# A change to a kernel

A Trainium2 kernel in raw Bass for eight cores. Each change is traced through the code before it is run; then its result is given, and at the end why.

## The inputs

From the reference program:

~~~python
D_MODEL = 1024
BATCH = 1
SEQ = 512
DEPTH = 1
DEC_BATCH = 1
DEC_SEQ = 32
PAST_LEN = 1024
CHUNK = 64
EPS = 1e-6
H_A = 8
Q_LORA = 384
KV_LORA = 256
NOPE = 64
ROPE = 32
V_A = 64
ROPE_THETA = 10000.0
Q_BLOCK = 128
MLA_SCALE = (NOPE + ROPE) ** -0.5
H_B = 8
DH_B = 64
BAND_PREV = 8
BAND = (BAND_PREV + 1) * CHUNK
WINDOW_B = BAND_PREV * CHUNK
REL_CLIP = 256
BAND_SCALE = DH_B ** -0.5
PEER_HEADS = 8
N_KEYS = 128
N_EXPERTS = N_KEYS * N_KEYS
D_KEY = 256
TOPK = 16
PEER_BLOCK = 128
PLE_DIM = 256
IN_SPLITS = (Q_LORA, KV_LORA, ROPE, H_B * DH_B, H_B * DH_B, H_B * DH_B, D_MODEL, D_MODEL)
IN_COLS = sum(IN_SPLITS)
kernel_name = "hybrid_mla_band_peer_stream_step"
_drawn_inputs = setup_inputs
def setup_inputs(seed: int = 0) -> dict:
    key = jax.random.key(seed)
    ks = iter(jax.random.split(key, 40))
    nrm = lambda shape, s=1.0: jax.random.normal(next(ks), shape, jnp.float32) * s
    gain = lambda shape: 1.0 + nrm(shape, 0.05)
    wb = min(WINDOW_B, PAST_LEN)
    return {
        "x_prompt": nrm((BATCH, SEQ, D_MODEL)),
        "x_sample": nrm((DEC_BATCH, DEC_SEQ, D_MODEL)),
        "cache_latent": nrm((DEPTH, DEC_BATCH, PAST_LEN, KV_LORA)),
        "cache_krope": nrm((DEPTH, DEC_BATCH, PAST_LEN, ROPE)),
        "cache_band_k": nrm((DEPTH, DEC_BATCH, wb, H_B, DH_B)),
        "cache_band_v": nrm((DEPTH, DEC_BATCH, wb, H_B, DH_B)),
        "p_prompt": nrm((DEPTH, BATCH, SEQ, PLE_DIM)),
        "p_sample": nrm((DEPTH, DEC_BATCH, DEC_SEQ, PLE_DIM)),
        "g_mix": gain((DEPTH, D_MODEL)),
        "w_in": nrm((DEPTH, D_MODEL, IN_COLS), D_MODEL ** -0.5),
        "g_q_lora": gain((DEPTH, Q_LORA)),
        "g_kv_lora": gain((DEPTH, KV_LORA)),
        "w_uq": nrm((DEPTH, Q_LORA, H_A * (NOPE + ROPE)), Q_LORA ** -0.5),
        "w_uk": nrm((DEPTH, KV_LORA, H_A, NOPE), KV_LORA ** -0.5),
        "w_uv": nrm((DEPTH, KV_LORA, H_A, V_A), KV_LORA ** -0.5),
        "rel_bias": nrm((DEPTH, H_B, 2 * REL_CLIP + 1), 0.1),
        "w_a_proj": nrm((DEPTH, H_A * V_A, D_MODEL), (H_A * V_A) ** -0.5),
        "w_b_proj": nrm((DEPTH, H_B * DH_B, D_MODEL), (H_B * DH_B) ** -0.5),
        "w_out": nrm((DEPTH, D_MODEL, D_MODEL), D_MODEL ** -0.5),
        "g_ffn": gain((DEPTH, D_MODEL)),
        "w_query": nrm((DEPTH, D_MODEL, PEER_HEADS * D_KEY), D_MODEL ** -0.5),
        "sub_keys": nrm((DEPTH, PEER_HEADS, 2, N_KEYS, D_KEY // 2), (D_KEY // 2) ** -0.5),
        "expert_u": nrm((DEPTH, N_EXPERTS, D_MODEL), D_MODEL ** -0.5),
        "expert_v": nrm((DEPTH, N_EXPERTS, D_MODEL), 0.5),
        "g_ple": gain((DEPTH, D_MODEL)),
        "w_ple_gate": nrm((DEPTH, D_MODEL, D_MODEL), D_MODEL ** -0.5),
        "w_ple_proj": nrm((DEPTH, PLE_DIM, D_MODEL), PLE_DIM ** -0.5),
        "g_final": gain((D_MODEL,)),
    }
def setup_inputs(seed=0):
    import zlib
    import numpy as np
    out = dict(_drawn_inputs(seed))
    spreads = {}
    factors = {'g_q_lora': 4.268, 'rel_bias': 3.13, 'g_ple': 6.317}
    for name, (base, spread) in spreads.items():
        noise = np.random.default_rng([zlib.crc32(name.encode()), seed]).standard_normal(out[name].shape)
        drawn = base * np.exp(spread * noise) if base else spread * noise
        out[name] = __import__('jax').numpy.asarray(drawn.astype(out[name].dtype))
    for name, factor in factors.items():
        out[name] = (out[name] * factor).astype(out[name].dtype)
    return out
~~~

## The kernel

This version passes the check below. Parts that the changes do not touch are left out, as marked.

~~~python
from contextlib import ExitStack
import numpy as np
import concourse.bass as bass
from concourse import mybir
F32 = mybir.dt.float32
F32R = mybir.dt.float32r
U32 = mybir.dt.uint32
ALU = mybir.AluOpType
ACT = mybir.ActivationFunctionType
AXX = mybir.AxisListType.X
AXXY = mybir.AxisListType.XY
CORES = 8
P = 128
D = 1024
KD = D // P
SEQ, SAMP, PAST = 512, 32, 1024
T = SEQ + SAMP
H2 = T // 2
CH = SEQ // CORES
OS = SAMP // CORES
R = CH + OS
OWN = SEQ - CH
QL, KVL, NOPE, ROPE = 384, 256, 64, 32
HEADS, PAIRS = 8, 4
NQ, NC = QL // P, KVL // P
LATW = KVL + 2 * ROPE
LATU = KVL + ROPE
LATQ = LATU // 4
MLA_SCALE = float(NOPE + ROPE) ** -0.5
BAND_SCALE = 0.125
WIN = 512
BANDK = WIN + SAMP
MLAK = PAST + SAMP
MLA3 = MLAK // 3
SR = HEADS * OS
NEG = -1e30
REMOVED = -3e38
EPS = 1e-6
TT = 5
KB = PAST // P + 1
NK = 128
TOPK = 16
BUFS = 6
SLOTS, SLOT = 5, 4096
C_IDENT, C_ONES, C_IOTA, C_PAIR, C_PAIRS, C_EPS, C_END = 0, 128, 256, 272, 400, 404, 405
G_MIX, G_Q, G_PLE, G_FFN, G_END = 0, 8, 11, 19, 27
PANELS = [("latent", 1), ("bk", 3), ("cq", 2), ("gate0", 4), ("up", 0), ("gate1", 1), ("bq", 2), ("gate2", 4), ("gate3", 1),
          ("bv", 0), ("mla_cache", 2), ("uv_bias", 4), ("band_cache", 3), ("a_proj", 1), ("b_proj", 0), ("out0", 2),
          ("out1", 4), ("query0", 1), ("query1", 3), ("query2", 0), ("query3", 2), ("ple0", 4)]
SLOT_OF = dict(PANELS)
X_SLOTS = [("up", 0), ("up", 2 * T), ("up", 4 * T), ("latent", KD * LATU)]
USED = {"latent": [("lat_out", 5), ("squared", KD)], "cq": [("cq_out", 1)], "gate0": [("gate_out", 1)], "up": [("qlat_out", 4)],
# ... lines 53 to 56 left out
UNITS = PAIRS + 1
SAMPLE_UNIT = 3
HALF = D // 2
ROUTE_PARTS = 16
EXP_PART = 10
SAMPLE_STEPS = 9
def picks_of(u):
    return SR * TOPK // P if u == SAMPLE_UNIT else TOPK
def pair_of(u):
    return u if u < SAMPLE_UNIT else u - 1
def schedule():
    items = [(u, k) for u in range(UNITS) for k in range(picks_of(u))]
    beside = [[] for _ in items]
    for at, names in [(0, "query_copy 2"), (2, "score 2"), (3, "repeat 1, repeat_copy 1"), (6, "score_copy 2, query 3"),
                      (9, "query_copy 3"), (16, "score 3"), (18, "score_copy 3"), (20, "value 0"), (22, "value_copy 0"),
                      (26, "score 4"), (28, "score_copy 4")]:
        for name in names.split(", "):
            what, u = name.split()
            beside[at].append((what, int(u)))
    for u, first, end in ((1, 0, 8), (2, 9, 19), (3, 19, 30), (4, 31, 42)):
        for j in range(ROUTE_PARTS):
            beside[first + j * (end - first) // ROUTE_PARTS].append(("part", u, j))
    first = items.index((SAMPLE_UNIT + 1, 0))
    for j, k in enumerate((1, 2, 4, 5, 7, 9, 11, 12, 13)):
        beside[first + k].append(("sample", j))
    def both(what, j):
        return [(what, j), (what + "_copy", j)]
    steps = both("query", 0) + [("rows", 0)] + both("score", 0) + [("norm", 0)] + both("repeat", 0)
    for j in range(ROUTE_PARTS):
        steps += {4: [("norm_sum", 0), ("norm_copy", 0)], 7: [("norm_inverse", 0)]}.get(j, []) + [("part", 0, j)]
    steps += both("query", 1) + both("score", 1) + [("query", 2)]
    for item, others in zip(items, beside):
        steps += [("pick",) + item] + others
    return steps
def rows_of(t):
    return P if t < TT - 1 else SAMP
def accumulate(nc, out, pairs):
    n = len(pairs)
    for j, (lhs, rhs) in enumerate(pairs):
        last = nc.tensor.matmul(out, lhs, rhs, start=j == 0, stop=j == n - 1)
    return last
def layer(nc, d):
    with ExitStack() as outer:
        named = {}
        def S(name):
            if name not in named:
                named[name] = outer.enter_context(nc.semaphore(name))
            return named[name]
        def sb(c, name, shape, dtype=F32):
            return c.enter_context(nc.sbuf_tensor(name, shape, dtype))
        ps = outer.enter_context(nc.psum_tensor("banks", [P, 8, 512], F32))
        with ExitStack() as c:
            ring = sb(c, "ring", [P, SLOTS, SLOT])
        ring_low = sb(outer, "ring_low", [P, SLOTS, SLOT], F32R)
# ... lines 111 to 114 left out
        small = sb(outer, "small", [P, 72])
        spare = sb(outer, "spare", [1, 8])
        with ExitStack() as c:
            h_low = sb(c, "h_low", [P, KD, T], F32R)
# ... lines 119 to 134 left out
            with ExitStack() as first:
                lat_high = sb(first, "lat_high", [P, KD, LATU], F32R)
                lat_low = sb(first, "lat_low", [P, KD, LATU], F32R)
            bandK = sb(c, "bandK", [P, PAIRS, T])
# ... lines 139 to 170 left out
        with ExitStack() as c:
# ... lines 172 to 186 left out
            qTS = sb(c, "qTS", [P, 2, HEADS * 36])
            score = sb(c, "score", [P, 2, NK])
            top = sb(c, "top", [P, 2, TOPK])
            at = sb(c, "at", [P, 2, TOPK], U32)
# ... lines 191 to 193 left out
            where = sb(c, "where", [P, TOPK], U32)
            part = sb(c, "part", [P, 2, TOPK], U32)
            partf = sb(c, "partf", [P, 2, TOPK])
            hit = sb(c, "hit", [P, 2, TOPK, TOPK])
# ... lines 198 to 214 left out
        def slot_in(name):
            before = [n for n, s in PANELS[1:] if s == SLOT_OF[name]]
            return S(f"slot_in{SLOT_OF[name]}"), 16 * (before.index(name) + 1)
        def panel(name, k, n, first=0):
            return ring[:, SLOT_OF[name], first:first + k * n].rearrange("p (k n) -> p k n", k=k)
        latw = panel("latent", KD, LATU)
# ... lines 221 to 229 left out
        steps = schedule()
        items = [s[1:] for s in steps if s[0] == "pick"]
        sr = slice(CH, R)
        W_CUT = KD // 2
        def low(name):
            return ring_low[:, SLOT_OF[name], 0:KD * 512].rearrange("p (k n) -> p k n", k=KD)
        def x_of(c):
            return x_in[c // 2][:, c % 2, :]
        def squared(c):
            return square[:, c if c < 2 else 1 + (c - 1) % 3, :]
        B_AT = [(b, slice(j * R, (j + 1) * R)) for b, n in ((2, 4), (3, 2), (4, 2)) for j in range(n)]
        OUT_AT = [(b, slice(j * R, (j + 1) * R)) for b, n in ((6, 4), (7, 2), (0, 1), (1, 1)) for j in range(n)]
        def columns(bank, n, width=R):
            return ps[:, bank, 0:n * width].rearrange("p (m t) -> p m t", m=n)
        def halves(i):
            return slice(i * H2, (i + 1) * H2)
        def unit_rows(j):
            return P if j < PAIRS else SR
        def norm_of(u):
            return small[:, 69:70] if u == SAMPLE_UNIT else small[:, 68:69]
        def routed_rows(u):
            return SR if u == SAMPLE_UNIT else P
        with nc.Block("layer") as block:
            @block.sync
            def _(sp):
                def load(tile, name, sem):
                    sp.dma_start(tile, d[name]).then_inc(S(sem), 16)
                def load_panel(name):
                    before = [n for n, s in PANELS if s == SLOT_OF[name]]
                    if name != before[0]:
                        for sem, value in USED[before[before.index(name) - 1]]:
                            sp.wait_ge(S(sem), value)
                    width = d[name].shape[1]
                    sp.dma_start(ring[:, SLOT_OF[name], 0:width], d[name]).then_inc(slot_in(name)[0], 16)
                load(gain[:, :], "gains", "gain_in")
                latent_rows = d["latent"].rearrange("p (c n) -> p c n", c=KD)
                for i in range(4):
                    sp.dma_start(x_in[i], d["xT"][:, 2 * i:2 * i + 2, :]).then_inc(S(f"x_in{i}"), 16)
                    cut = slice(2 * i, 2 * i + 2)
                    sp.dma_start(latw[:, cut, :], latent_rows[:, cut, 0:LATU]).then_inc(S(f"x_in{i}"), 16)
                load(const[:, :], "consts", "const_in")
                for name in ("bk", "cq", "gate0"):
# ... lines 272 to 321 left out
            def _(pool):
# ... lines 323 to 340 left out
                                            w_high[:, W_CUT:KD, :].bitcast(F32), ALU.subtract).then_inc(S("tail_ready"), 1)
                pool.wait_ge(S("tables_in"), 16 * 3)
                pool.wait_ge(S("bandV_out"), TT)
                nc.gpsimd.tensor_tensor(xgT[:, :, :], xT[:, :, :], gain[:, G_FFN:G_FFN + KD].unsqueeze(2).to_broadcast([P, KD, R]),
                                        ALU.mult).then_inc(S("pool_step"), 1)
                pool.wait_ge(S("hfT_in"), KD)
                nc.gpsimd.memset(qTS[:, :, :], 0.0).then_inc(S("pool_step"), 1)
                nc.gpsimd.tensor_copy(spread[:, :, :].rearrange("p c (a t) -> p c a t", t=OS),
                                      hfT[:, :, CH:R].unsqueeze(2).to_broadcast([P, KD, SR, OS])).then_inc(S("pool_step"), 1)
                for i, (u, k) in enumerate(items):
                    if i >= BUFS:
                        pool.wait_ge(S("expert_used"), i - BUFS + 1)
                    if k == 0:
                        pool.wait_ge(S("idx_ready"), u + 1)
                    which = idxS[:, k:k + 1] if u == SAMPLE_UNIT else idx[:, u, k:k + 1]
                    nc.gpsimd.indirect_dma_start(buf[:, i % BUFS, :], None, d["uv"],
                                                 bass.IndirectOffsetOnAxis(which, 0)).then_inc(S(f"expert_in{i % BUFS}"), 16)
            @block.tensor
            def _(pe):
                def await_panel(name):
                    pe.wait_ge(*slot_in(name))
                def turned(out, tile, n):
                    return nc.tensor.transpose(out, tile, const[0:n, C_IDENT:C_IDENT + n])
                for c in range(KD):
                    pe.wait_ge(S("lat_high_ready"), c // 2 + 1)
                    pe.wait_ge(S("high_ready"), c + 1)
                    for t in range(TT - 1):
                        nc.tensor.matmul(ps[:, 2 + t, 0:LATU], h_high[:, c, t * P:(t + 1) * P], lat_high[:, c, :],
                                         start=c == 0, stop=False)
                    pe.wait_ge(S("low_ready"), c + 1)
                    for t in range(TT - 1):
                        nc.tensor.matmul(ps[:, 2 + t, 0:LATU], h_low[:, c, t * P:(t + 1) * P], lat_high[:, c, :],
                                         start=False, stop=False)
                    pe.wait_ge(S("lat_low_ready"), c // 2 + 1)
                    for t in range(TT - 1):
                        last = nc.tensor.matmul(ps[:, 2 + t, 0:LATU], h_high[:, c, t * P:(t + 1) * P], lat_low[:, c, :],
                                                start=False, stop=c == KD - 1)
                        if c == KD - 1:
                            last.then_inc(S("lat_out"), 1)
                pe.wait_ge(S("tail_ready"), KD)
                for c in range(KD):
                    for a in range(4):
                        last = nc.tensor.matmul(ps[32 * a:32 * a + SAMP, 6, 0:LATQ], h_tail[:, c, SEQ - OWN:T - OWN],
                                                latw[:, c, LATQ * a:LATQ * (a + 1)], start=c == 0, stop=c == KD - 1)
                last.then_inc(S("lat_out"), 1)
                pe.wait_ge(S("const_in"), 16)
                pe.wait_ge(S("squares_added"), KD - 1)
                for j, first, (t0, m) in [(i, 0, (i * P, P)) for i in range(TT - 1)] + [(TT - 1, 32 * a, (SEQ, SAMP)) for a in range(4)]:
                    last = nc.tensor.matmul(ps[first:first + m, 7, 300 + j:301 + j], square[:, 0, t0:t0 + m],
                                            const[:, C_ONES:C_ONES + 1], start=True, stop=True)
                last.then_inc(S("rcol_out"), 1)
                for i in (1, 0):
                    nc.tensor.matmul(ps[:, (0, 7)[i], 0:H2], const[:, C_ONES:C_ONES + P], square[:, 0, halves(i)],
                                     start=True, stop=True).then_inc(S("summed"), 1)
                def two_tiles(bank, at, w, col, rows, start, stop):
                    for n in range(2):
                        last = nc.tensor.matmul(ps[64 * n:64 * n + 64, bank, at], w[:, col + 64 * n:col + 64 * n + 64], rows,
                                                start=start, stop=stop)
                    return last
                def columns_out(bank, w, rows, n, first=0):
                    for m in range(n):
                        for c in range(rows.shape[1]):
                            last = two_tiles(bank, slice(m * R, (m + 1) * R), w[:, c, :], first + m * P, rows[:, c, :],
                                             c == 0, c == rows.shape[1] - 1)
                    return last
                def band_keys(i):
# ... lines 407 to 418 left out
                    for c in range(KD):
                        if i == 0 and c == 0:
                            pe.wait_ge(S("low_ready"), KD + 1)
                        if i == 0 and c == W_CUT:
                            pe.wait_ge(S("tail_ready"), KD + 1)
                        last = nc.tensor.matmul(out, low("bk")[:, c, f], h_high[:, c, t], start=False, stop=c == KD - 1)
                    last.then_inc(S("bandK_out"), 1)
                def gate_columns(i, bank):
                    await_panel(f"gate{i}")
                    columns_out(bank, panel(f"gate{i}", KD, 512), hn, 4).then_inc(S("gate_out"), 1)
                def band_values(t):
                    rows, out = slice(t * P, (t + 1) * P), ps[:, t % 2, :]
                    pe.wait_ge(S("bandV_in"), 4 + max(0, t - 1))
                    if t == 0:
                        pe.wait_ge(S("bandK_in"), 2 * PAIRS)
                        pe.wait_ge(S("high_ready"), KD + 4)
                    for c in range(KD):
                        nc.tensor.matmul(out, h_high[:, c, rows], w_high[:, c, :], start=c == 0, stop=False)
                    for c in range(KD):
                        nc.tensor.matmul(out, h_low[:, c, rows], w_high[:, c, :], start=False, stop=False)
                    for c in range(KD):
                        if t == 0 and c == 0:
                            pe.wait_ge(S("low_ready"), KD + 2)
                        if t == 0 and c == W_CUT:
                            pe.wait_ge(S("tail_ready"), KD + 2)
                        last = nc.tensor.matmul(out, h_high[:, c, rows], low("bv")[:, c, :], start=False, stop=c == KD - 1)
                    last.then_inc(S("bandV_out"), 1)
                def sample_values():
                    await_panel("bv")
                    pe.wait_ge(S("bandK_in"), 2 * PAIRS - 1)
                    w = panel("bv", KD, 512)
                    for c in range(KD):
                        for a in range(4):
                            last = nc.tensor.matmul(ps[32 * a:32 * a + SAMP, 1, 0:P], h_tail[:, c, SEQ - OWN:T - OWN],
                                                    w[:, c, a * P:(a + 1) * P], start=c == 0, stop=c == KD - 1)
                    last.then_inc(S("bandV_out"), 1)
# ... lines 455 to 516 left out
                MLA_BANK = (5, 6, 7, 2)
# ... lines 518 to 543 left out
                def turn_prob(j, bank):
                    for b in range(4):
                        last = turned(ps[:, bank, b * P:(b + 1) * P], prob[:, j, b * P:(b + 1) * P], P)
                    last.then_inc(S("prob_turned"), 1)
# ... lines 548 to 639 left out
                for m in range(KD):
                    for c in range(KD):
                        if m == 0 and c in (0, 4, 6):
                            pe.wait_ge(S("merged"), 1 + max(0, c // 2 - 1))
                        last = two_tiles(*OUT_AT[m], w[m // 4][:, c, :], (m % 4) * P, mergedT[:, c, :], c == 0, c == KD - 1)
                    if m in (3, 5, 6, 7):
                        last.then_inc(S("out_out"), 1)
                def sample_turned(out, tile):
                    return nc.tensor.transpose(out, tile, const[sr, C_IDENT + CH:C_IDENT + R])
                def rows_in(sample):
                    if not sample:
                        pe.wait_ge(S("x_ready"), 4)
                    for c in range(KD // 2):
                        for n in range(2):
                            if sample:
                                out, rows = ps[sr, 4 + n, c * P:(c + 1) * P], xT[:, 4 * n + c, CH:R]
                            else:
                                out, rows = ps[64 * n:64 * n + 64, 0, c * P:(c + 1) * P], xT[:, 4 * n + c, 0:CH]
                            nc.tensor.matmul(out, rows, const[:, C_IDENT:C_IDENT + P], start=c == 0, stop=False)
                def repeat(s):
                    if s:
                        pe.wait_ge(S("rep_in"), 1)
                        pe.wait_ge(S("pool_step"), 10)
                    for c in range(KD):
                        out, ident = ps[:, 4 + c // 4, (c % 4) * P:(c % 4 + 1) * P], const[:, C_IDENT:C_IDENT + P]
                        if s:
                            last = nc.tensor.matmul(out, spread[:, c, :], ident, start=True, stop=True)
                        else:
                            for n in range(2):
                                last = nc.tensor.matmul(out[64 * n:64 * n + 64, :], hfT[:, c, 0:CH], ident, start=True, stop=True)
                    last.then_inc(S("rep_out"), 1)
                def norms():
                    pe.wait_ge(S("x_squared"), 1)
                    for c in range(KD):
                        for n in range(2):
                            nc.tensor.matmul(ps[64 * n:64 * n + 64, 1, 0:1], x_square[:, c, 0:CH], const[:, C_ONES:C_ONES + 1],
                                             start=c == 0, stop=c == KD - 1)
                    for c in range(KD):
                        last = nc.tensor.matmul(ps[:, 1, 4:4 + OS], const[:, C_ONES:C_ONES + P], x_square[:, c, CH:R],
                                                start=c == 0, stop=c == KD - 1)
                    last.then_inc(S("ffn_summed"), 1)
                def query_of(j):
                    await_panel(f"query{j}")
                    w = panel(f"query{j}", KD, 512)
                    if j >= 2:
                        pe.wait_ge(S("qTS_in"), j - 1)
                    for m in range(4):
                        for c in range(KD):
                            if j == 0 and m == 0:
                                pe.wait_ge(S("hfT_in"), c + 1)
                            last = two_tiles(2 + j % 2, slice(m * R, (m + 1) * R), w[:, c, :], m * P, hfT[:, c, :],
                                             c == 0, c == KD - 1)
                    last.then_inc(S("query_out"), 1)
# ... lines 693 to 712 left out
                def value():
                    pe.wait_ge(S("last_in"), 16 * 5)
                    pe.wait_ge(S("ffn_rooted"), 1)
                    for c in range(2):
                        for n in range(2):
                            last = nc.tensor.matmul(ps[64 * n:64 * n + 64, 1, :], pT[:, c, 0:CH], ple_proj[:, c, HALF * n:HALF * (n + 1)],
                                                    start=c == 0, stop=c == 1)
                    last.then_inc(S("ple_value_out"), 1)
# ... lines 721 to 745 left out
                i = 0
                for step in steps:
                    if step[0] == "value":
                        value()
                    elif step[0] == "query":
                        query_of(step[1])
                    elif step[0] == "rows":
                        rows_in(False)
                    elif step[0] == "norm":
                        norms()
                    elif step[0] == "score":
                        scores(step[1])
                    elif step[0] == "repeat":
                        repeat(step[1])
                    elif step[0] == "sample":
                        sample_step(step[1])
                    if step[0] != "pick":
                        continue
                    u, k = step[1:]
                    if u == SAMPLE_UNIT and k == 0:
                        pe.wait_ge(S("rep_in"), 2)
                        rows_in(True)
                    pe.wait_ge(S("diag_ready"), i + 1)
                    for n in range(2):
                        vector = buf[:, i % BUFS, D + HALF * n:D + HALF * (n + 1)]
                        if u == SAMPLE_UNIT:
                            last = nc.tensor.matmul(ps[sr, 4 + n, :], diag[:, i % 4, 0:OS], vector,
                                                    start=False, stop=k == picks_of(u) - 1)
                        else:
                            last = nc.tensor.matmul(ps[64 * n:64 * n + 64, 0, :], diag[:, i % 4, :], vector,
                                                    start=False, stop=i == len(items) - 1)
                    last.then_inc(S("expert_used"), 1)
                    i += 1
                def joined(first, col):
                    pairs = const[:, C_PAIR:C_PAIR + P]
                    accumulate(nc, ps[:, 4, col:col + 1], [(pairs, small[:, first + n:first + n + 1]) for n in range(2)]
                               ).then_inc(S("norm_joined"), 1)
# ... lines 783 to 786 left out
                quarter_of = HALF // 2
                for part in range(2):
                    for i in range(4):
                        if part == 0:
                            pe.wait_ge(S("hpT_in"), i + 1)
                        for c in (i, KD // 2 + i):
                            for n in range(2):
                                last = nc.tensor.matmul(ps[64 * n:64 * n + 64, 2 - part, 0:quarter_of], hpT[:, c, :],
                                                        ple_gate[n][:, c, quarter_of * part:quarter_of * (part + 1)],
                                                        start=c == 0, stop=c == KD - 1)
                        if part == 0 and i == 2:
                            pe.wait_ge(S("ple_squared"), 2)
                            joined(60, 0)
                    last.then_inc(S("ple_out"), 1)
                pe.wait_ge(S("fin_squared"), 2)
                joined(62, 1)
            @block.scalar
            def _(act):
                def copy(out, src, sem, scale=1.0):
                    nc.scalar.activation(out, src, ACT.Copy, scale=scale).then_inc(S(sem), 1)
                count = [0]
                def done(ins):
                    count[0] += 1
                    ins.then_inc(S("scalar_step"), 1)
                def after():
                    act.wait_ge(S("scalar_step"), count[0])
                def copy_step(out, src, scale=1.0):
                    done(nc.scalar.activation(out, src, ACT.Copy, scale=scale))
                def fetch_table(function, col):
                    nc.scalar.activation(spare[0:1, col:col + 1], const[0:1, C_ONES:C_ONES + 1], function)
                def root(out, src, n, sem):
                    nc.scalar.activation(out, src, ACT.Sqrt, bias=const[0:out.shape[0], C_EPS:C_EPS + 1], scale=1.0 / n
                                         ).then_inc(S(sem), 1)
                act.wait_ge(S("gain_in"), 16)
                for i in range(4):
                    act.wait_ge(S(f"x_in{i}"), 32)
                    for c in (2 * i, 2 * i + 1):
                        nc.scalar.activation(h_high[:, c, :], x_of(c), ACT.Copy, scale=gain[:, G_MIX + c:G_MIX + c + 1]
                                             ).then_inc(S("high_ready"), 1)
                        if c % 2 == 0:
                            nc.scalar.activation(lat_high[:, c:c + 2, :], latw[:, c:c + 2, :], ACT.Copy
                                                 ).then_inc(S("lat_high_ready"), 1)
                    for c in (2 * i, 2 * i + 1):
                        if c >= 4:
                            act.wait_ge(S("squares_added"), c - 3)
                        nc.scalar.activation(squared(c), x_of(c), ACT.Square).then_inc(S("squared"), 1)
                act.wait_ge(*slot_in("bk"))
                for cut in (slice(0, W_CUT), slice(W_CUT, KD)):
                    nc.scalar.activation(w_high[:, cut, :], panel("bk", KD, 512)[:, cut, :], ACT.Copy).then_inc(S("high_ready"), 1)
                for n, i in enumerate((1, 0)):
                    act.wait_ge(S("summed"), n + 1)
                    root(rstd[:, i, :], ps[:, (0, 7)[i], 0:H2], D, "rooted")
                root(rcol[:, 0:TT], ps[:, 7, 300:300 + TT], D, "rooted")
                act.wait_ge(S("pool_step"), 1)
                act.wait_ge(S("inverted"), 1)
                for t in range(TT):
                    act.wait_ge(S("lat_out"), t + 1)
                    n = rows_of(t)
                    if t < TT - 1:
                        copy(lat[:, t, :], ps[:, 2 + t, 0:LATU], "lat_in", rcol[:, t:t + 1])
                    else:
                        for a in range(4):
                            r = slice(32 * a, 32 * a + SAMP)
                            part = nc.scalar.activation(lat[0:SAMP, t, LATQ * a:LATQ * (a + 1)], ps[r, 2 + t, 0:LATQ], ACT.Copy,
                                                        scale=rcol[r, t:t + 1])
                        part.then_inc(S("lat_in"), 1)
                    act.wait_ge(S("lat_in"), t + 1)
                    done(nc.scalar.activation(krT[:, 0:KVL], lat[:, t, 0:KVL], ACT.Square, accum_out=small[:, t:t + 1]))
# ... lines 855 to 862 left out
                def sigmoid(i, bank):
                    act.wait_ge(S("gate_out"), i + 1)
                    nc.scalar.activation(gateT[:, i // 2, 4 * (i % 2):4 * (i % 2) + 4, :], columns(bank, 4), ACT.Sigmoid
                                         ).then_inc(S("gate_in"), 1)
# ... lines 867 to 885 left out
                for cut in (slice(0, W_CUT), slice(W_CUT, KD)):
                    nc.scalar.activation(w_high[:, cut, :], panel("bv", KD, 512)[:, cut, :], ACT.Copy).then_inc(S("high_ready"), 1)
                sigmoid(3, 4)
                fetch_table(ACT.Exp, 0)
                def values_in(t):
                    act.wait_ge(S("bandV_out"), t + 2)
                    copy(bandV[:, t, :], ps[:, t % 2, :], "bandV_in", rcol[:, t:t + 1])
# ... lines 893 to 910 left out
                def band_softmax(j):
                    act.wait_ge(S("band_peaked"), j + 1)
                    tile, n = (prob[:, j, :], P) if j < PAIRS else (probS[:, 0:BANDK], SR)
                    nc.scalar.activation(tile, tile, ACT.Exp, bias=small[0:n, 24 + j:25 + j],
                                         accum_out=small[0:n, 32 + j:33 + j]).then_inc(S("band_exp"), 1)
# ... lines 916 to 931 left out
                def sample_step(j):
                    if j in (1, 7):
                        sums, roots = (43, 44) if j == 1 else (46, 47)
                        act.wait_ge(S("sample_added"), 2 if j == 1 else 4)
                        done(nc.scalar.activation(y_sample[sr, :], x[sr, :], ACT.Square, accum_out=small[sr, sums:sums + 1]))
                        after()
# ... lines 938 to 949 left out
                i = 0
                for step in steps:
                    j = step[1]
                    if step[0] == "query_copy":
# ... lines 954 to 959 left out
                    elif step[0] == "score_copy":
                        n = routed_rows(j)
                        act.wait_ge(S("route_scored"), j + 1)
                        if j:
                            act.wait_ge(S("score_free"), j)
                        copy(score[0:n, :, :], ps[0:n, 6 + j % 2, 0:2 * NK].rearrange("p (s k) -> p s k", s=2), "score_in")
                    elif step[0] == "norm_copy":
                        act.wait_ge(S("ffn_sums_in"), 2)
                        root(small[:, 40:42], small[:, 70:72], D, "ffn_rooted")
# ... lines 969 to 975 left out
                    elif step[0] == "sample":
                        sample_step(j)
                    elif step[0] == "part" and step[2] == EXP_PART:
                        n = routed_rows(j)
                        act.wait_ge(S("exp_wanted"), j + 1)
# ... lines 981 to 998 left out
                fetch_table(ACT.Sigmoid, 3)
                act.wait_ge(S("ple_inverted"), 1)
                for n in range(2):
                    cols = slice(HALF // 2 * n, HALF // 2 * (n + 1))
                    act.wait_ge(S("ple_out"), n + 1)
                    nc.scalar.activation(gate2[:, cols], ps[:, 2 - n, 0:HALF // 2], ACT.Sigmoid, scale=small[:, 65:66]
                                         ).then_inc(S("pgate_in"), 1)
                    if n == 1:
                        fetch_table(ACT.Sqrt, 4)
                    act.wait_ge(S("ple_squared"), 2)
                    act.wait_ge(S("ple_added"), n + 1)
                    nc.scalar.activation(square2[:, cols], x2[:, cols], ACT.Square, accum_out=small[:, 62 + n:63 + n]
                                         ).then_inc(S("fin_squared"), 1)
                act.wait_ge(S("norm_joined"), 2)
                root(small[:, 66:67], ps[:, 4, 1:2], D, "fin_rooted")
            @block.vector
            def _(dve):
                tensor_tensor, tensor_scalar, tensor_copy = nc.vector.tensor_tensor, nc.vector.tensor_scalar, nc.vector.tensor_copy
                count = [0]
                def done(ins):
                    count[0] += 1
                    ins.then_inc(S("vector_step"), 1)
                def after():
                    dve.wait_ge(S("vector_step"), count[0])
                dve.wait_ge(S("gain_in"), 16)
                def add_square(c):
                    if c > 1:
                        dve.wait_ge(S("squares_added"), c - 1)
                    dve.wait_ge(S("squared"), c + 1)
                    tensor_tensor(square[:, 0, :], square[:, 0, :], squared(c), ALU.add).then_inc(S("squares_added"), 1)
                for c in range(KD):
                    dve.wait_ge(S("high_ready"), c + 1)
                    nc.vector.scalar_tensor_tensor(h_low[:, c, :], x_of(c), gain[:, G_MIX + c:G_MIX + c + 1],
                                                   h_high[:, c, :].bitcast(F32), ALU.mult, ALU.subtract
                                                   ).then_inc(S("low_ready"), 1)
                    if c % 2 == 0:
                        dve.wait_ge(S("lat_high_ready"), c // 2 + 1)
                        tensor_tensor(lat_low[:, c:c + 2, :], latw[:, c:c + 2, :], lat_high[:, c:c + 2, :].bitcast(F32),
                                      ALU.subtract).then_inc(S("lat_low_ready"), 1)
                    if c >= 2:
                        add_square(c - 1)
                add_square(KD - 1)
                def values_low(name, n):
                    dve.wait_ge(S("high_ready"), KD + n)
                    if name == "bv":
                        dve.wait_ge(S("bandV_out"), 1)
                    tensor_tensor(low(name)[:, 0:W_CUT, :], panel(name, KD, 512)[:, 0:W_CUT, :], w_high[:, 0:W_CUT, :].bitcast(F32),
                                  ALU.subtract).then_inc(S("low_ready"), 1)
                def band_key(i):
                    dve.wait_ge(S("bandK_out"), i + 1)
                    tensor_tensor(bandK[:, i // 2, halves(i % 2)], ps[:, 1 - i % 2, 0:H2], rstd[:, i % 2, :], ALU.mult
                                  ).then_inc(S("bandK_in"), 1)
                values_low("bk", 1)
                dve.wait_ge(S("rooted"), 3)
                nc.vector.reciprocal(rcol[:, 0:TT], rcol[:, 0:TT]).then_inc(S("inverted"), 1)
                nc.vector.reciprocal(rstd[:, 1, :], rstd[:, 1, :]).then_inc(S("inverted"), 1)
                dve.wait_ge(S("inverted"), 2)
                dve.wait_ge(S("tail_ready"), KD)
                tensor_tensor(hn[:, :, :], h_tail[:, :, 0:R], rstd[:, 1, OWN - H2:OWN - H2 + R].unsqueeze(1).to_broadcast([P, KD, R]),
                              ALU.mult).then_inc(S("hn_ready"), 1)
                nc.vector.reciprocal(rstd[:, 0, :], rstd[:, 0, :]).then_inc(S("inverted"), 1)
# ... lines 1060 to 1120 left out
                def latent_peak(j):
                    dve.wait_ge(S("scored"), j + 1)
                    n = unit_rows(j)
                    if j < PAIRS:
                        done(tensor_tensor(prob[:, j, :], ps[:, (5, 6, 7, 2)[j], :], mask[:, :], ALU.add))
                        after()
                    src, axes = (prob[:, j, :], AXX) if j < PAIRS else (ps[0:SR, 2:5, 0:MLA3], AXXY)
                    done(nc.vector.tensor_reduce(small[0:n, 48 + j:49 + j], src, axes, ALU.max, negate=True))
                    after()
                    tensor_scalar(small[0:n, 24 + j:25 + j], small[0:n, 48 + j:49 + j], MLA_SCALE, None, ALU.mult
                                  ).then_inc(S("mla_peaked"), 1)
                def scale(j, tile, prefix):
                    dve.wait_ge(S(f"{prefix}_exp"), j + 1)
                    n = unit_rows(j)
                    done(nc.vector.reciprocal(small[0:n, 54 + j:55 + j], small[0:n, 32 + j:33 + j]))
                    after()
                    tensor_scalar(tile, tile, small[0:n, 54 + j:55 + j], None, ALU.mult).then_inc(S(f"{prefix}_ready"), 1)
# ... lines 1138 to 1148 left out
                def band_peak(j):
# ... lines 1150 to 1159 left out
                    dve.wait_ge(S("biased"), j + 1)
                    nc.vector.tensor_reduce(small[0:n, 24 + j:25 + j], tile, AXX, ALU.max, negate=True).then_inc(S("band_peaked"), 1)
                for j in range(2):
                    band_peak(j)
# ... lines 1164 to 1202 left out
                for n, (first, end) in enumerate(((0, 4), (4, 6), (6, KD))):
                    rows = slice(first, end)
                    dve.wait_ge(S("b_out"), n + 1)
                    done(tensor_tensor(gateT[:, 1, rows, :], gateT[:, 1, rows, :], columns((2, 3, 4)[n], end - first), ALU.mult))
                    after()
                    tensor_tensor(mergedT[:, rows, :], gateT[:, 0, rows, :], gateT[:, 1, rows, :], ALU.add).then_inc(S("merged"), 1)
                dve.wait_ge(S("pool_step"), 8)
                for n, (first, end) in enumerate(((0, 4), (4, 6), (6, 7), (7, KD))):
# ... lines 1211 to 1214 left out
                for n, (first, end) in enumerate(((0, 4), (4, 6), (6, 7), (7, KD))):
                    rows = slice(first, end)
                    tensor_tensor(xT[:, rows, :], xT[:, rows, :], columns((6, 7, 0, 1)[n], end - first), ALU.add
                                  ).then_inc(S("x_ready"), 1)
                def sixteen(lists):
                    for value, spare, tops, index in lists:
                        done(nc.vector.max(tops[:, 0:8], value))
                    yield
                    after()
                    for value, spare, tops, index in lists:
                        done(nc.vector.max_index(index[:, 0:8], tops[:, 0:8], value))
                        done(nc.vector.match_replace(spare, tops[:, 0:8], value, REMOVED))
                    yield
                    after()
                    for value, spare, tops, index in lists:
                        done(nc.vector.max(tops[:, 8:16], spare))
                    yield
                    after()
                    for value, spare, tops, index in lists:
                        done(nc.vector.max_index(index[:, 8:16], tops[:, 8:16], spare))
                    yield
                    after()
                def route(u):
                    n = routed_rows(u)
                    r = slice(0, n)
                    dve.wait_ge(S("score_in"), u + 1)
                    yield from sixteen([(score[r, s, :], rest[r, s, :], top[r, s, :], at[r, s, :]) for s in range(2)])
                    tensor_copy(atf[r], at[r]).then_inc(S("score_free"), 1)
                    done(tensor_tensor(cand[r, :].rearrange("p (a b) -> p a b", a=TOPK),
                                       top[r, 0, :].unsqueeze(2).to_broadcast([n, TOPK, TOPK]),
                                       top[r, 1, :].unsqueeze(1).to_broadcast([n, TOPK, TOPK]), ALU.add))
                    yield
                    after()
                    yield from sixteen([(cand[r, :], left[r, :], best[r, :], where[r, :])])
                    done(tensor_scalar(part[r, 0, :], where[r, :], 4, None, ALU.logical_shift_right))
                    done(tensor_scalar(part[r, 1, :], where[r, :], TOPK - 1, None, ALU.bitwise_and))
                    done(tensor_copy(total[r, 1:2], best[r, 0:1]))
                    yield
                    after()
                    done(tensor_copy(partf[r], part[r]))
                    tensor_scalar(best[r, :], best[r, :], total[r, 1:2], None, ALU.subtract).then_inc(S("exp_wanted"), 1)
                    yield
                    after()
                    done(tensor_tensor(hit[r], partf[r].unsqueeze(3).to_broadcast([n, 2, TOPK, TOPK]),
                                       const[r, C_IOTA:C_IOTA + TOPK].unsqueeze(1).unsqueeze(1).to_broadcast([n, 2, TOPK, TOPK]),
                                       ALU.is_equal))
                    yield
                    dve.wait_ge(S("score_free"), u + 1)
                    after()
                    done(tensor_tensor(hit[r], hit[r], atf[r].unsqueeze(2).to_broadcast([n, 2, TOPK, TOPK]), ALU.mult))
                    yield
                    after()
                    done(nc.vector.tensor_reduce(pick[r], hit[r], AXX, ALU.add))
                    yield
                    after()
                    done(nc.vector.scalar_tensor_tensor(pick[r, 0, :], pick[r, 0, :], float(NK), pick[r, 1, :], ALU.mult, ALU.add))
                    after()
                    if u != SAMPLE_UNIT:
                        tensor_copy(idx[r, u, :], pick[r, 0, :]).then_inc(S("idx_ready"), 1)
                    else:
                        for q in range(4):
                            last = tensor_copy(idxS[q * SR:(q + 1) * SR, :], pick[r, 0, 4 * q:4 * q + 4])
                        last.then_inc(S("idx_ready"), 1)
                    dve.wait_ge(S("exp_done"), u + 1)
                    done(nc.vector.reciprocal(total[r, 0:1], total[r, 0:1]))
                    yield
                    after()
                    done(tensor_scalar(g[r, u, :], pickf[r, :], total[r, 0:1], None, ALU.mult))
                    if u == SAMPLE_UNIT:
                        after()
                        for q in range(4):
                            done(tensor_copy(gS[q * SR:(q + 1) * SR, :], g[r, u, 4 * q:4 * q + 4]))
                    yield
                def weigh(i):
                    u, k = items[i]
                    dve.wait_ge(S("activated"), i + 1)
                    if i >= 4:
                        dve.wait_ge(S("expert_used"), i - 3)
                    pairs, weight = ((const[:, C_PAIR:C_PAIR + CH], g[:, u, k:k + 1]) if u != SAMPLE_UNIT else
                                     (const[:, C_PAIRS:C_PAIRS + OS], gS[:, k:k + 1]))
                    tensor_scalar(diag[:, i % 4, 0:pairs.shape[1]], pairs, act_[:, i % 4:i % 4 + 1], weight, ALU.mult, ALU.mult
                                  ).then_inc(S("diag_ready"), 1)
                def sample_step(j):
                    if j == 0:
                        dve.wait_ge(S("expert_used"), items.index((SAMPLE_UNIT + 1, 0)))
                        for n in range(2):
                            cols = slice(HALF * n, HALF * (n + 1))
                            tensor_copy(x[sr, cols], ps[sr, 4 + n, :]).then_inc(S("sample_added"), 1)
                    if j == 2:
                        dve.wait_ge(S("sample_turned"), 1)
# ... lines 1305 to 1330 left out
                routing = [route(u) for u in range(UNITS)]
                for step in steps:
                    if step[0] == "norm_sum":
                        dve.wait_ge(S("ffn_summed"), 1)
                        tensor_copy(small[:, 70:71], ps[:, 1, 0:1]).then_inc(S("ffn_sums_in"), 1)
                        nc.vector.scalar_tensor_tensor(small[:, 60:64], ps[:, 1, 4:4 + OS], 1.0, const[:, C_PAIRS:C_PAIRS + OS],
                                                       ALU.mult, ALU.mult, accum_out=small[:, 71:72]).then_inc(S("ffn_sums_in"), 1)
                    elif step[0] == "norm_inverse":
                        dve.wait_ge(S("ffn_rooted"), 1)
                        nc.vector.reciprocal(small[:, 68:70], small[:, 40:42]).then_inc(S("ffn_inverted"), 1)
                    elif step[0] == "part":
                        next(routing[step[1]])
                    elif step[0] == "sample":
# ... lines 1344 to 1349 left out
                    if i == 0:
                        dve.wait_ge(S("rep_in"), 1)
                    if step[1] == SAMPLE_UNIT and step[2] == 0:
                        dve.wait_ge(S("rep_in"), 2)
                    row = buf[:, i % BUFS, 0:D]
                    nc.vector.scalar_tensor_tensor(row, row, 1.0, (repS if step[1] == SAMPLE_UNIT else rep)[:, :],
                                                   ALU.mult, ALU.mult, accum_out=pre[:, i % 4:i % 4 + 1]).then_inc(S("dotted"), 1)
                    if waiting is not None:
# ... lines 1358 to 1385 left out
OUTS = {"o_y": [R, D], "o_latent": [R, KVL], "o_krope": [R, ROPE], "o_bk": [P, PAIRS, R], "o_bv": [R, 512],
        "o_kept": [2 * (WIN - SAMP) // CORES, 512]}
def program(nc, shapes):
    d = {n: nc.dram_tensor(f"in_{n}", s, F32, kind="ExternalInput").ap() for n, s in shapes.items()}
    for n, s in OUTS.items():
        d[n] = nc.dram_tensor(n, s, F32, kind="ExternalOutput").ap()
    layer(nc, d)
def kernel(**inputs):
# ... lines 1394 to 1396 left out
    def tiled(w):
        k, n = w.shape
        return w.reshape(k // P, P, n).transpose(1, 0, 2).reshape(P, -1)
    def swapped(w):
        return np.concatenate([w[..., ROPE // 2:], w[..., :ROPE // 2]], -1)
# ... lines 1402 to 1417 left out
    every["cache_krT"] = np.tile(v["cache_krope"][0, 0].T, (4, 1))
# ... lines 1419 to 1430 left out
    for n, a in (("g_ffn", "g_ffn"), ("g_fin", "g_final")):
        every[n] = np.tile(v[a].reshape(1, D), (R, 1))
    every["g_fin2"] = np.repeat(v["g_final"].reshape(2, 1, HALF), CH, 1).reshape(P, HALF)
    every["gkv"] = np.tile(v["g_kv_lora"].reshape(1, KVL), (P, 1))
# ... lines 1435 to 1457 left out
    for core in range(CORES):
# ... lines 1459 to 1461 left out
        rows = np.concatenate([own, ownS])
# ... lines 1463 to 1475 left out
        m["mask"] = np.tile(np.where(later, np.float32(NEG), np.float32(0.0)), (P, 1))
# ... lines 1477 to 1494 left out
    def joined(parts):
        return np.concatenate([p[:CH] for p in parts])[None], np.concatenate([p[CH:] for p in parts])[None]
# ... lines 1497 to 1506 left out
~~~

## The check

Each version is built for the chip and then run in the instruction-level simulator with its race detector on. The run must end, and the outputs must be finite and agree with the reference within bounds. A version can fail by a data race, a semaphore race, a deadlock, NaN or inf, wrong values, a read of memory that it has not written, or a refusal by the build. The simulator fills memory that was never written with NaN and refuses most reads of bytes that still belong to an earlier tile.

## Change 1, to the kernel above

~~~diff
--- before.py
+++ after.py
@@ -81,9 +81,9 @@
         beside[first + k].append(("sample", j))
     def both(what, j):
         return [(what, j), (what + "_copy", j)]
-    steps = both("query", 0) + [("rows", 0)] + both("score", 0) + [("norm", 0)] + both("repeat", 0)
+    steps = both("query", 0) + [("rows", 0)] + both("score", 0) + both("repeat", 0) + [("norm", 0)]
     for j in range(ROUTE_PARTS):
-        steps += {4: [("norm_sum", 0), ("norm_copy", 0)], 7: [("norm_inverse", 0)]}.get(j, []) + [("part", 0, j)]
+        steps += {9: [("norm_copy", 0)], 15: [("norm_sum", 0), ("norm_inverse", 0)]}.get(j, []) + [("part", 0, j)]
     steps += both("query", 1) + both("score", 1) + [("query", 2)]
     for item, others in zip(items, beside):
         steps += [("pick",) + item] + others
@@ -817,13 +817,15 @@
                 def root(out, src, n, sem):
                     nc.scalar.activation(out, src, ACT.Sqrt, bias=const[0:out.shape[0], C_EPS:C_EPS + 1], scale=1.0 / n
                                          ).then_inc(S(sem), 1)
+                act.wait_ge(S("spare_set"), 1)
+                nc.scalar.activation(spare[0:1, 5:6], spare[0:1, 6:7], ACT.Copy)
                 act.wait_ge(S("gain_in"), 16)
                 for i in range(4):
                     act.wait_ge(S(f"x_in{i}"), 32)
                     for c in (2 * i, 2 * i + 1):
                         nc.scalar.activation(h_high[:, c, :], x_of(c), ACT.Copy, scale=gain[:, G_MIX + c:G_MIX + c + 1]
                                              ).then_inc(S("high_ready"), 1)
-                        if c % 2 == 0:
+                        if c % 2 == 0 and c > 0:
                             nc.scalar.activation(lat_high[:, c:c + 2, :], latw[:, c:c + 2, :], ACT.Copy
                                                  ).then_inc(S("lat_high_ready"), 1)
                     for c in (2 * i, 2 * i + 1):
@@ -1020,7 +1022,10 @@
                     ins.then_inc(S("vector_step"), 1)
                 def after():
                     dve.wait_ge(S("vector_step"), count[0])
+                nc.vector.memset(spare[0:1, 6:7], 0.0).then_inc(S("spare_set"), 1)
                 dve.wait_ge(S("gain_in"), 16)
+                dve.wait_ge(S("x_in0"), 32)
+                tensor_copy(lat_high[:, 0:2, :], latw[:, 0:2, :]).then_inc(S("lat_high_ready"), 1)
                 def add_square(c):
                     if c > 1:
                         dve.wait_ge(S("squares_added"), c - 1)
@@ -1275,9 +1280,9 @@
                         for q in range(4):
                             last = tensor_copy(idxS[q * SR:(q + 1) * SR, :], pick[r, 0, 4 * q:4 * q + 4])
                         last.then_inc(S("idx_ready"), 1)
+                    yield
                     dve.wait_ge(S("exp_done"), u + 1)
                     done(nc.vector.reciprocal(total[r, 0:1], total[r, 0:1]))
-                    yield
                     after()
                     done(tensor_scalar(g[r, u, :], pickf[r, :], total[r, 0:1], None, ALU.mult))
                     if u == SAMPLE_UNIT:
~~~

### Trace

1. The diff, hunk by hunk.
 - `schedule()`: `norm` moves behind `both("repeat", 0)`; `norm_copy` goes before part 9, `norm_sum` and `norm_inverse` before part 15. Touched: PSUM banks 1, 4, 5; `small`; `ffn_summed`, `ffn_sums_in`, `ffn_rooted`, `ffn_inverted`.
 - Scalar start: a wait on `spare_set`, then a Copy from `spare[0:1, 6:7]` to column 5.
 - Scalar loop: the `lat_high` copy for c = 0 is dropped, with its `lat_high_ready` increment.
 - Vector start: a memset of `spare` column 6, a wait for `x_in0` at 32, a `tensor_copy` into `lat_high[:, 0:2, :]`, and an increment of `lat_high_ready`.
 - `route`: a `yield` moves from behind the reciprocal to before the `exp_done` wait.

2. Does `route` still yield 16 times? Parts 0 to 3 are the first `sixteen`, part 4 forms `cand`, parts 5 to 8 are the second `sixteen`. Part 9 makes `part`, part 10 posts `exp_wanted`, parts 11 to 13 cover `hit` and `pick`, and part 14 posts `idx_ready`. Part 15 now waits for `exp_done`, takes the reciprocal and forms `g`, then yields. That is 16, and `after()` still separates the reciprocal from its reader.

3. Can the norm order deadlock for u = 0? Vector issues parts 0 to 14, `norm_sum` (`ffn_sums_in` to 2), `norm_inverse` (waits `ffn_rooted`), then part 15. Scalar issues `norm_copy` (waits `ffn_sums_in` 2), then the part-10 exp (waits `exp_wanted` 1). The root follows the sums, the inverse follows the root, and the exp can follow both. `exp_done` is wanted only in part 15, after `norm_inverse`, so an exp that waits for the inverse closes no cycle. The exp's own lines are left out.

4. Do the banks survive the move? `norms()` writes bank 1, columns 0 and 4 to 7; `repeat(0)` writes banks 4 and 5. The next printed writer of bank 1 is `value()`, which has `pe.wait_ge(S("ffn_rooted"), 1)`; that comes after both Vector reads. `repeat(0)` reads `hfT`, whose eight pieces `query_of(0)` awaited through `hfT_in` c+1. Whether `rep` and `x_square` share bytes is in left-out lines.

5. Does the warm-up Copy read written bytes? Column 6 is written by the memset, which increments `spare_set`, and Scalar waits for 1. Column 5 lies inside `[1, 8]`, and the printed `fetch_table` columns are 0, 3 and 4. Both operands are legal SBUF accesses.

6. Is the new `tensor_copy` legal and fed? `latw` and `lat_high` slices are both `[P, 2, LATU]`. `x_in0` reaches 32 only when both 16-increments have arrived, for x and for the latent slice, so its source has landed.

7. Who increments `lat_high_ready` now? Before, Scalar alone gave 1, 2, 3, 4 at c = 0, 2, 4, 6, so value n meant that pairs 0 to n-1 were written. Now Vector gives one for pair 0 and Scalar gives three for pairs 1 to 3. The total stays 4, but the meaning of each value below it depends on which engine comes first.

8. Is Scalar's c = 2 increment held behind Vector's? Scalar's waits up to it are `spare_set` 1, `gain_in` 16, `x_in0` 32 and `x_in1` 32. `spare_set` comes from the memset, which stands before the `tensor_copy`, so it says nothing about the copy. `act.wait_ge(S("squares_added"), c - 3)` applies only at c >= 4. Thus nothing orders the c = 2 increment behind Vector's.

9. Which wait can the wrong increment meet? The tensor engine at c = 0 has `pe.wait_ge(S("lat_high_ready"), 1)` and `high_ready` 1, then reads `lat_high[:, 0, :]`. `high_ready` comes from Scalar alone. If Vector is delayed, Scalar's pair-1 increment makes the value 1 while pair 0 is unwritten. The overview page of the Trainium skill says that engines run in parallel and synchronize only through semaphores. At c = 2 the wait for 2 needs both of the first increments or two of Scalar's; the second of Scalar's, at c = 4, comes after `squared` work and its own waits. The first wait is already ambiguous.

10. Does a later line repair pair 0's ordering for the tensor engine? `low_ready` 1 comes from Vector after the copy, but it is awaited only after the first `h_high` by `lat_high` matmuls. It comes too late for them.

11. Forecast: the schedule and `yield` moves appear consistent. The fault is `lat_high_ready`, a counter fed by two unordered engines, whose wait for 1 either increment can satisfy. It is present on every schedule as an ordering fault, even where timing delivers Vector's copy first. The underlying unprotected read of `lat_high` is the same fault seen as a data race; the counter ambiguity is the more direct report.

Verdict before the run: it fails with a semaphore race (chance of passing: 7 in 100).

### Result

The version failed with a semaphore race.

~~~text
SemaphoreRace: Activation (I-2616) increments semaphore 151:lat_high_ready from 1 to 2 and is not ordered after PE (I-451)'s wait for it >= 1, which can be met by DVE (I-3056) (incremented it to 1) and also by this update: on hardware the wait may pass after either.
~~~

## Trying a fix

Steps 7 to 9 found it. The PE wait for `lat_high_ready` at least 1 should be met by DVE's pair-0 `tensor_copy`, whose increment the message names; Activation's increment, from 1 to 2 here, is Scalar's copy at c = 2, unordered with both.

~~~diff
--- before.py
+++ after.py
@@ -826,4 +826,6 @@
                         nc.scalar.activation(h_high[:, c, :], x_of(c), ACT.Copy, scale=gain[:, G_MIX + c:G_MIX + c + 1]
                                              ).then_inc(S("high_ready"), 1)
+                        if c == 2:
+                            act.wait_ge(S("lat_high_ready"), 1)
                         if c % 2 == 0 and c > 0:
                             nc.scalar.activation(lat_high[:, c:c + 2, :], latw[:, c:c + 2, :], ACT.Copy
~~~

Scalar's first increment now follows Vector's, which the waits for 1 count, so it is ordered after a counted increment and can no longer stand in for it. Value n again means n pairs, and the total of 4 stays for any left-out wait. Vector's copy needs only `gain_in` and `x_in0`, so no cycle forms. The remaining risk is a hidden fault in the moved norm steps, whose left-out lines cannot be checked. Chance of passing: 87 in 100.

The patched version passed the check.

The run confirms that Scalar's added wait closes the reported race and that no further fault shows, though the patched version was not run on a chip. The patch cures the fault for both readers, PE and Vector's `lat_low` step. It gives up some overlap: Scalar's copy of pair 1 and all its later work now wait for Vector's copy of pair 0. A semaphore of its own for pair 0 would avoid that order.

## Why change 1 failed

An increment that a wait did not count is harmless if it is ordered after that wait, or after the increments that the wait counted; the message reports one ordered after neither. Before the change Scalar made all four increments in queue order, so 1 always meant pair 0.

A chip could be harmed: if Vector's copy is late, PE multiplies unwritten `lat_high` (not run). Vector's own read for `lat_low` had the same ambiguous wait. The Vector skill page says that the DRAIN does not make a same-engine read after a write safe, but also that one intervening Vector operation removed the stale read in its measurements. The `h_low` instruction stands between the copy and this read, so harm there is less likely than at PE.

The trace in hindsight. The forecast reached the real cause, and steps 7 to 9 decided it. The recount agrees: 16 yields in `route`, three Scalar increments plus one from Vector, and `squares_added` waits from c = 4. Step 9 names PE as the reader but passes over Vector's own wait for 1 before `lat_low`, which Scalar's added wait also protects. Steps 3 and 4 rested partly on left-out lines (the exp, the bytes of `rep` and `x_square`). The patched version keeps the schedule, `yield` and warm-up edits and passes the check, which settles those doubts for the simulator only.

To carry over. When one of several increments of a semaphore moves to another engine, check for each wait value whether the remaining producer can reach it first. If nothing orders the two producers, a count that either can reach first no longer says which piece is written.
